# A change to a kernel

A Trainium2 kernel in Tile for eight cores. Each change is traced through the code before it is run; then its result is given, and at the end why.

## The inputs

From the reference program:

~~~python
D_MODEL = 1024
BATCH = 1
SEQ = 512
DEPTH = 1
CHUNK = 64
Q_BLOCK = 128
HEAD_DIM = 64
N_HEADS_DSA = 8
N_HEADS_SB = 8
IDX_HEADS = 8
IDX_DIM = 64
TOPK_MAX = 256
N_REL_BUCKETS = 32
REL_MAX_DIST = 128
D_FF = 2816
CONV_WIDTH = 3
LN_EPS = 1e-5
DEEPNORM_ALPHA = (2.0 * DEPTH) ** 0.25
DEEPNORM_BETA = (8.0 * DEPTH) ** -0.25
WIDTH_DSA = N_HEADS_DSA * HEAD_DIM
WIDTH_SB = N_HEADS_SB * HEAD_DIM
IN_SIZES = (WIDTH_DSA, WIDTH_DSA, WIDTH_DSA, IDX_HEADS * IDX_DIM, IDX_DIM, IDX_HEADS,
            WIDTH_SB, WIDTH_SB, WIDTH_SB, D_MODEL, D_MODEL)
N_IN = sum(IN_SIZES)
IN_OFFSETS = tuple(int(o) for o in np.cumsum(IN_SIZES)[:-1])
kernel_name = 'hybrid_dsa_stickbreak_convffn_deepnorm'
_drawn_inputs = setup_float32
def setup_float32(seed: int = 0) -> dict:
    key = jax.random.key(0)
    ks = jax.random.split(key, 16)
    f32 = jnp.float32
    nrm = lambda k, shape, scale: jax.random.normal(k, shape, f32) * scale
    return {
        'x': nrm(ks[0], (BATCH, SEQ, D_MODEL), 1.0),
        'rel_bias': nrm(ks[1], (N_REL_BUCKETS, N_HEADS_DSA), 0.5),
        'w_in': nrm(ks[2], (DEPTH, D_MODEL, N_IN), D_MODEL ** -0.5),
        'b_gates': nrm(ks[3], (DEPTH, 2, D_MODEL), 0.02),
        'w_branch_dsa': nrm(ks[4], (DEPTH, WIDTH_DSA, D_MODEL), WIDTH_DSA ** -0.5),
        'w_branch_sb': nrm(ks[5], (DEPTH, WIDTH_SB, D_MODEL), WIDTH_SB ** -0.5),
        'w_out': nrm(ks[6], (DEPTH, D_MODEL, D_MODEL), DEEPNORM_BETA * D_MODEL ** -0.5),
        'ln1_g': 1.0 + nrm(ks[7], (DEPTH, D_MODEL), 0.02),
        'ln1_b': nrm(ks[8], (DEPTH, D_MODEL), 0.02),
        'w_ffn_in': nrm(ks[9], (DEPTH, D_MODEL, 2 * D_FF), D_MODEL ** -0.5),
        'conv_w': nrm(ks[10], (DEPTH, CONV_WIDTH, D_FF), CONV_WIDTH ** -0.5),
        'conv_b': nrm(ks[11], (DEPTH, D_FF), 0.02),
        'w_ffn_out': nrm(ks[12], (DEPTH, D_FF, D_MODEL), DEEPNORM_BETA * D_FF ** -0.5),
        'ln2_g': 1.0 + nrm(ks[13], (DEPTH, D_MODEL), 0.02),
        'ln2_b': nrm(ks[14], (DEPTH, D_MODEL), 0.02),
    }
def setup_float32(seed=0):
    import zlib
    import numpy as np
    out = dict(_drawn_inputs(seed))
    spreads = {}
    factors = {'rel_bias': 2.856,
     'b_gates': 33.916,
     'ln1_g': 2.73,
     'ln1_b': 2.835,
     'conv_b': 8.0,
     'ln2_g': 7.491,
     'ln2_b': 7.867}
    for name, (base, spread) in spreads.items():
        noise = np.random.default_rng([zlib.crc32(name.encode()), seed]).standard_normal(out[name].shape)
        drawn = base * np.exp(spread * noise) if base else spread * noise
        out[name] = __import__('jax').numpy.asarray(drawn.astype(out[name].dtype))
    for name, factor in factors.items():
        out[name] = (out[name] * factor).astype(out[name].dtype)
    return out
def setup_inputs():
    return {k: jnp.asarray(v).astype(jnp.bfloat16) for k, v in setup_float32(0).items()}
~~~

## The kernel

This version passes the check below.

~~~python
import numpy as np
import ml_dtypes
import concourse.bass as bass
from concourse import mybir
from concourse.masks import make_identity
BF = mybir.dt.bfloat16
F32 = mybir.dt.float32
AF = mybir.ActivationFunctionType
ALU = mybir.AluOpType
AX = mybir.AxisListType
NEG = -1.0e30
ALPHA = 2.0 ** 0.25
EPS = 1e-5
ALL = [list(range(8))]
def input_shard_spec():
    return {}
def _bucket(rel):
    nb, max_exact = 16, 8
    side = np.where(rel > 0, nb, 0)
    n = np.abs(rel)
    nf = np.maximum(n, 1).astype(np.float32)
    large = max_exact + (
        np.log(nf / np.float32(max_exact)).astype(np.float32)
        / np.float32(np.log(128 / max_exact))
        * np.float32(nb - max_exact)
    ).astype(np.int32)
    large = np.minimum(large, nb - 1)
    return side + np.where(n < max_exact, n, large)
def _consts():
    bf = ml_dtypes.bfloat16
    p = np.arange(128)
    ident = (p[:, None] == p[None, :]).astype(np.float32)
    negtri = np.where(p[:, None] >= p[None, :], -1.0, 0.0)
    negones = np.full((128, 128), -1.0)
    diagneg = np.where(p[:, None] >= p[None, :], NEG, 0.0)
    keep = np.where(p[:, None] < p[None, :], 1.0, 0.0)
    e64 = ((p[:, None] % 64) == (p[None, :] % 64)).astype(np.float32)
    flip = (p[:, None] == (p[None, :] // 64) * 64 + 63 - p[None, :] % 64).astype(np.float32)
    cb = np.concatenate([ident, negtri, negones, diagneg, keep, e64, flip, e64 * (p[:, None] < 64), e64 * (p[:, None] >= 64)], 1).astype(bf)
    swap = (p[:, None] == (p[None, :] ^ 64)).astype(np.float32)
    cf = np.concatenate([swap, e64 / 1024.0, -e64 / 1024.0, np.full((128, 128), 1.0 / 1024.0)], 1).astype(np.float32)
    rel = np.arange(1024) - 511
    oh = (np.arange(32)[:, None] == _bucket(rel)[None, :]).astype(bf)
    s = np.arange(512)
    mrow = np.zeros((8, 3, 512), np.float32)
    for r in range(8):
        mrow[r, 0] = np.where(s >= 64 * (r + 1), NEG, 0.0)
        mrow[r, 1] = -(s // 16) * 16 * 2.0 ** -40
        mrow[r, 2] = -(s % 16) * 2.0 ** -40
    return cb, cf, oh, mrow.astype(bf)
def kernel(tc, ins, outs):
    nc = tc.nc
    out = outs[0][0]
    cb_np, cf_np, oh_np, mrow_np = _consts()
    cb_d = nc.inline_tensor(cb_np, name="cb_tab")
    cf_d = nc.inline_tensor(cf_np, name="cf_tab")
    oh_d = nc.inline_tensor(oh_np, name="oh_tab")
    mrow_d = nc.inline_tensor(mrow_np, name="mrow_tab")
    pid = nc.sync.partition_id()
    pida = nc.scalar.partition_id()
    x = ins["x"][0]
    w_in = ins["w_in"][0].rearrange("(a p) c -> p a c", p=128)
    with (
        tc.sbuf_pool(name="sb", bufs=1) as P,
        tc.psum_pool(name="ps", bufs=8) as PS,
        tc.tile_pool(name="dr", bufs=1, space=bass.MemoryType.DRAM) as DR,
    ):
        cnt = [0]
        def sb(shape, dt=BF, name=None, tag=None):
            cnt[0] += 1
            nm = name or f"t{cnt[0]}"
            return P.tile(shape, dt, name=nm, tag=tag or nm)
        def ps(shape, dt=F32, name=None):
            cnt[0] += 1
            return PS.tile(shape, dt, name=name or f"p{cnt[0]}", tag="ps")
        def mm(o, l, r, start, stop):
            nc.tensor.matmul(o, l, r, start=start, stop=stop)
        V, A, G, T, SY = nc.vector, nc.scalar, nc.gpsimd, nc.tensor, nc.sync
        ET = mybir.EngineType
        sched = tc.manual_schedule(engines={ET.PE, ET.Activation, ET.DVE, ET.Pool, ET.SP})
        sched.__enter__()
        zz = sb([128, 512], name="zz")
        V.memset(zz[:], 0.0)
        def warm(n):
            pw = ps([128, 512])
            for _ in range(n):
                mm(pw[:], zz[:, 0:128], zz[:], True, True)
        xin = sb([128, 4, 1024], name="xin", tag="TA")
        wkq = sb([128, 8, 136], name="wkq", tag="TJ")
        def xload(a):
            SY.dma_start(out=xin[:, a], in_=x[a * 128:(a + 1) * 128, :])
        xload(0)
        xload(1)
        SY.dma_start(out=wkq[:, :, 64:136], in_=w_in[:, :, 2048:2120])
        xload(2)
        pid = nc.sync.partition_id()
        SY.dma_start(out=wkq[:, :, 0:64], in_=w_in[:, :, bass.ds(pid * 64 + 1536, 64)])
        xload(3)
        ident = sb([128, 128], name="ident")
        make_identity(nc, ident[:])
        pidg = nc.gpsimd.partition_id()
        xo = sb([128, 512], name="xo")
        for h in range(2):
            SY.dma_start(out=xo[h * 64:(h + 1) * 64], in_=x[bass.ds(pid * 64, 64), h * 512:(h + 1) * 512])
        e64a = sb([128, 64], name="e64a")
        G.tensor_tensor(e64a[:], ident[:, 0:64], ident[:, 64:128], op=ALU.add)
        ones3 = sb([3, 64], name="ones3")
        G.memset(ones3[:], 1.0)
        cand = sb([128, 130], F32, name="cand")
        G.memset(cand[:, 129:130], -1.0e29)
        epst = sb([128, 1], F32, name="epst")
        G.memset(epst[:], EPS)
        mrow = sb([3, 512], name="mrow")
        G.dma_start(out=mrow[:], in_=mrow_d[bass.ds(pidg, 1)].rearrange("o a s -> (o a) s"))
        oh = sb([32, 576], name="oh")
        G.dma_start(out=oh[:], in_=oh_d[:, bass.ds(pidg * (-64) + 448, 576)])
        rb = sb([32, 8], name="rb")
        G.dma_start(out=rb[:], in_=ins["rel_bias"][:, :])
        wqk = {}
        for nm, off in (("q", 0), ("k", 512), ("v", 1024)):
            wqk[nm] = sb([128, 8, 2, 64], name=f"wp_{nm}")
            for j in range(2):
                if nm == "v":
                    continue
                SY.dma_start(out=wqk[nm][:, :, j], in_=w_in[:, :, bass.ds(pid * 64 + (off + 2120 * j), 64)])
        r1 = sb([18, 128], name="r1")
        G.dma_start(out=r1[0:8], in_=ins["ln1_g"][0].rearrange("(a p) -> a p", p=128))
        G.dma_start(out=r1[8:16], in_=ins["ln1_b"][0].rearrange("(a p) -> a p", p=128))
        G.dma_start(out=r1[16:18], in_=ins["b_gates"][0].rearrange("g (a p) -> (g a) p", p=128)[bass.ds(pidg * 2, 2), :])
        c1 = sb([4, 352], name="c1")
        G.dma_start(out=c1[0:3], in_=ins["conv_w"][0][:, bass.ds(pidg * 352, 352)])
        G.dma_start(out=c1[3:4], in_=ins["conv_b"][:, bass.ds(pidg * 352, 352)])
        us = sb([128, 3, 514], name="us", tag="TF")
        xT = sb([128, 8, 512], name="xT", tag="TC")
        kqa = ps([128, 384], name="kqa")
        kqb = ps([128, 128], name="kqb")
        def hold(i_, on):
            tc.add_manual_dep(
                i_.ins, on.ins.name,
                mybir.DependencyInfo(mybir.DependencyClass.Sync, mybir.DependencyReason.DATA),
                reason="hold",
            )
        def kq_mm(a):
            cs = slice(a * 128, (a + 1) * 128)
            for k in range(8):
                nc.tensor.matmul(kqa[:, cs] if a < 3 else kqb[:], wkq[:, k, 0:128], xT[:, k, cs], start=k == 0, stop=k == 7)
        warm(5)
        for a in range(4):
            pt0 = ps([128, 4, 128], BF)
            pt1 = ps([128, 4, 128], BF)
            for k in range(8):
                T.transpose((pt0, pt1)[k // 4][:, k % 4], xin[:, a, k * 128:(k + 1) * 128], ident[:])
            V.tensor_copy(xT[:, 0:4, a * 128:(a + 1) * 128], pt0[:])
            A.copy(xT[:, 4:8, a * 128:(a + 1) * 128], pt1[:])
            if a == 2:
                kq_mm(0)
                kq_mm(1)
        pt = ps([128, 4, 2, 64], BF)
        for c in range(4):
            T.transpose(pt[:, c], xo[:, c * 128:(c + 1) * 128], ident[:])
        kq_mm(2)
        xoT = sb([128, 2, 4, 2, 64], name="xoT")
        for j in range(2):
            V.tensor_copy(xoT[:, :, :, j], pt[:].rearrange("p c h t -> p h c t"))
        xoTk = xoT[:].rearrange("p h c j t -> p (h c) j t")
        kq_mm(3)
        qiT = sb([64, 512], name="qiT", tag="TM")
        A.copy(qiT[:, 0:384], kqa[0:64])
        qi_ev = A.copy(qiT[:, 384:512], kqb[0:64])
        cb = sb([128, 9, 128], name="cb")
        for j in range(2):
            i_ = SY.dma_start(out=wqk["v"][:, :, j], in_=w_in[:, :, bass.ds(pid * 64 + (1024 + 2120 * j), 64)])
            if j == 0:
                hold(i_, qi_ev)
        cbi = SY.dma_start(out=cb[:], in_=cb_d[:, :].rearrange("p (a b) -> p a b", a=9))
        negtri, negones, diagneg, keep, e64, flip, e64lo, e64hi = (cb[:, i] for i in range(1, 9))
        wg = sb([128, 8, 256], name="wg", tag="TF")
        SY.dma_start(out=wg[:], in_=w_in[:, :, bass.ds(pid * 256 + 3656, 256)])
        cf = sb([128, 4, 128], F32, name="cf")
        SY.dma_start(out=cf[:], in_=cf_d[:, :].rearrange("p (a b) -> p a b", a=4))
        wbs = sb([128, 4, 1024], name="wbs")
        wbs_s = ins["w_branch_sb"][0].rearrange("(a p) c -> p a c", p=128)
        for i in range(4):
            SY.dma_start(out=wbs[:, i], in_=wbs_s[:, i])
        qir = sb([128, 8, 64], name="qir")
        with tc.collective(replica_groups=ALL, shared_outs=[qir[64:128]], sems=1) as cc:
            (r,) = cc.sems
            n = cc.remote_dma_broadcast_einops(qir[64:128], qiT[:].rearrange("p (s t) -> p s t", s=8), remote_sem=r, rearrange="R p S t -> S p R t")
            cc.wait_inc(r, n, acquire=[qir[64:128]])
        kiT = sb([128, 512], name="kiT", tag="TI")
        V.tensor_copy(kiT[64:128, 0:384], kqa[64:128])
        V.tensor_copy(kiT[64:128, 384:512], kqb[64:128])
        wps = ps([128, 8])
        for k in range(8):
            mm(wps[:], xoTk[:, k].rearrange("p j t -> p (j t)"), wkq[:, k, 128:136], k == 0, k == 7)
        wsel = sb([128, 4], F32, name="wsel")
        V.tensor_copy(wsel[0:64], wps[0:64, 0:8:2])
        V.tensor_copy(wsel[64:128], wps[64:128, 1:8:2])
        sw = sb([128, 4, 64], name="sw")
        for p in range(4):
            G.tensor_scalar(sw[:, p], e64a[:], wsel[:, p:p + 1], 1.0, ALU.mult, ALU.mult)
        qT = sb([128, 512], name="qT")
        warm(3)
        pq = ps([128, 512])
        def q_mm(k):
            mm(pq[:], wqk["q"][:, k].rearrange("p j c -> p (j c)"), xT[:, k], k == 0, k == 7)
        rl = sb([128, 4, 512], name="rl", tag="TD")
        for p in range(4):
            dps = ps([128, 512])
            mm(dps[:], qir[64:128, 2 * p:2 * p + 2].rearrange("p h t -> p (h t)"), kiT[64:128], True, True)
            if p % 2 == 0:
                A.activation(rl[:, p], dps[:], AF.Relu)
            else:
                V.tensor_scalar(rl[:, p], dps[:], 0.0, None, ALU.max)
        for k in range(4):
            q_mm(k)
        scps = ps([128, 256])
        hsl = [slice(0, 64), slice(64, 128)]
        hcs = [slice(0, 256), slice(256, 512)]
        for h in range(2):
            mm(scps[hsl[h]], ones3[:], mrow[:, hcs[h]], True, False)
        for p in range(4):
            for h in range(2):
                mm(scps[hsl[h]], sw[:, p], rl[:, p, hcs[h]], False, p == 3)
        for k in range(4, 8):
            q_mm(k)
        A.activation(qT[:], pq[:], AF.Copy, scale=0.125)
        sc = sb([128, 256], F32, name="sc")
        V.tensor_copy(sc[:], scps[:])
        wk = sb([128, 256], F32, name="wkb")
        top = sb([128, 128], F32, name="top")
        src = sc
        for i in range(16):
            V.max(top[:, 8 * i:8 * i + 8], src[:])
            if i < 15:
                V.match_replace(wk[:], top[:, 8 * i:8 * i + 8], src[:], -3.0e38)
                src = wk
        vec = sb([8, 576], name="vec")
        for j in range(2):
            vps = ps([8, 288])
            mm(vps[:], rb[:], oh[:, j * 288:(j + 1) * 288], True, True)
            A.copy(vec[:, j * 288:(j + 1) * 288], vps[:])
        tl = sb([128, 1], name="tl")
        A.activation(tl[:], zz[:, 0:1], AF.Softplus)
        vecd = DR.tile([8, 576], BF, name="vecd")
        SY.dma_start(out=vecd[:], in_=vec[:])
        bias = sb([128, 4, 512], name="bias", tag="TE")
        vap = vecd[:]
        for h2 in range(2):
            SY.dma_start(
                out=bias[h2 * 64:(h2 + 1) * 64],
                in_=bass.AP(vap.tensor, h2 * 576, [[1, 64], [1152, 4], [1, 512]]),
            )
        kT = sb([128, 512], name="kT")
        pk = ps([128, 512])
        for k in range(8):
            mm(pk[:], wqk["k"][:, k].rearrange("p j c -> p (j c)"), xT[:, k], k == 0, k == 7)
        A.copy(kT[:], pk[:])
        pv = ps([128, 4, 128])
        for s in range(4):
            for k in range(8):
                mm(pv[:, s], xT[:, k, s * 128:(s + 1) * 128], wqk["v"][:, k].rearrange("p j c -> p (j c)"), k == 0, k == 7)
        va = sb([128, 4, 64], name="va")
        vs = sb([128, 4, 2, 64], name="vs")
        A.copy(va[:], pv[:, :, 0:64])
        qr = sb([64, 8, 64], name="qr")
        ek = sb([64, 8, 512], name="ek")
        ev = sb([128, 8, 4, 64], name="ev")
        with tc.collective(replica_groups=ALL, shared_outs=[qr[:], ek[:], ev[:]], sems=1) as cc:
            (r,) = cc.sems
            n = cc.remote_dma_broadcast_einops(qr[:], qT[0:64].rearrange("p (s t) -> p s t", s=8), remote_sem=r, rearrange="R p S t -> S p R t")
            n += cc.remote_dma_broadcast_einops(ek[:], kT[0:64], remote_sem=r, repeat="R p s -> S p R s")
            n += cc.remote_dma_broadcast_einops(ev[:], va[:], remote_sem=r, repeat="R p a d -> S p R a d")
            cc.wait_inc(r, n, acquire=[qr[:], ek[:], ev[:]])
        z01 = ps([128, 512])
        z13 = ps([128, 512])
        z2 = ps([128, 256])
        zt = [z01[:], z13[:, 0:384], z2[:], z13[:, 384:512]]
        L = [sb([128, 512 - 128 * j], name=f"L{j}") for j in range(4)]
        AT = [sb([128, 512 - 128 * j], name=f"AT{j}") for j in range(4)]
        kS, qS = kT[64:128], qT[64:128]
        for j in range(4):
            nc.tensor.matmul(zt[j], kS[:, j * 128:(j + 1) * 128], qS[:, j * 128:512], start=j < 3, stop=True, skip_group_check=True)
            nc.tensor.matmul(zt[j][:, 0:128], ident[:], diagneg, start=False, stop=True, skip_group_check=True)
        for j in (3, 2, 1, 0):
            A.activation(L[j][:], zt[j], AF.Softplus)
        A.activation(tl[:], zz[:, 0:1], AF.Exp)
        for j in range(2):
            A.copy(vs[:, :, j], pv[:, :, 64:128])
        ptr = ps([128, 18], BF)
        T.transpose(ptr[:], r1[:], ident[0:18, 0:18])
        cols = sb([128, 18], F32, name="cols")
        A.copy(cols[:], ptr[:])
        bg = sb([128, 2], F32, name="bg")
        A.mul(bg[:], cols[:, 16:18], 0.5)
        cvc = sb([128, 3, 4], F32, name="cvc")
        G.memset(cvc[:], 0.0)
        ptc = ps([128, 3, 4], BF)
        for i, m in enumerate((128, 128, 96)):
            T.transpose(ptc[0:m, i], c1[:, i * 128:i * 128 + m], ident[0:4, 0:4])
        A.copy(cvc[:, 0:2], ptc[:, 0:2])
        A.copy(cvc[0:96, 2], ptc[0:96, 2])
        gt = sb([128, 2, 512], name="gt")
        def gate(j):
            pg = ps([128, 512])
            for k in range(8):
                mm(pg[:], wg[:, k, j * 128:(j + 1) * 128], xT[:, k], k == 0, k == 7)
            A.activation(gt[:, j], pg[:], AF.Tanh, bias=bg[:, j:j + 1], scale=0.5)
        def sbacc(j):
            for jj in range(j + 1, 4):
                o = (jj - j) * 128
                nc.tensor.matmul(zt[j][:, o:], negones, L[jj][:], start=False, stop=False, skip_group_check=True)
            nc.tensor.matmul(zt[j], negtri, L[j][:], start=False, stop=True, skip_group_check=True)
            A.activation(AT[j][:], zt[j], AF.Exp)
        gate(0)
        sbacc(3)
        sbacc(2)
        gate(1)
        sbacc(1)
        sbacc(0)
        gr = sb([128, 8, 2, 64], name="gr")
        gta = gr[:, 0:4].rearrange("p r j t -> p (r j) t")
        gtb = gr[:, 4:8].rearrange("p r j t -> p (r j) t")
        lg = [ps([128, 512], name=f"lg{p}") for p in range(4)]
        for p in range(4):
            mm(lg[p][:], flip, bias[:, p], True, False)
        yps = ps([128, 512])
        for j in range(4):
            mm(yps[:, j * 128:512], vs[:, j].rearrange("p j d -> p (j d)"), AT[j][:], j == 0, j == 3)
        ysT = sb([128, 512], name="ysT", tag="TI")
        A.activation(ysT[:], yps[:], AF.Copy, scale=0.5)
        tps = ps([128, 128])
        mm(tps[:], cf[:, 0], top[:], True, True)
        for p in range(4):
            for h2 in range(2):
                mm(lg[p][h2 * 64:(h2 + 1) * 64], qr[:, 2 * p + h2], ek[:, 2 * p + h2], False, False)
        ysr = sb([128, 8, 64], name="ysr")
        with tc.collective(replica_groups=ALL, shared_outs=[gr[:], ysr[:]], sems=2) as cc:
            n = [
                cc.remote_dma_broadcast_einops(gr[:], gt[:].rearrange("p j (s t) -> p j s t", s=8), remote_sem=cc.sems[0], rearrange="R p j S t -> S p R j t"),
                cc.remote_dma_broadcast_einops(ysr[:], ysT[:].rearrange("p (s t) -> p s t", s=8), remote_sem=cc.sems[1], rearrange="R p S t -> S p R t"),
            ]
            cc.wait_inc(cc.sems[1], n[1], acquire=[ysr[:]])
            cc.wait_inc(cc.sems[0], n[0], acquire=[gr[:]])
        y2 = sb([128, 4, 64], name="y2")
        for h2 in range(2):
            sl = slice(h2 * 64, (h2 + 1) * 64)
            G.tensor_copy(y2[sl], ysr[sl, h2:8:2])
        bulk = []
        win = [3]
        def bload(dst, src_, on=None):
            i = SY.dma_start(out=dst, in_=src_)
            if on is not None:
                hold(i, on)
            if len(bulk) >= win[0]:
                tc.add_manual_dep(
                    i.ins, bulk[-win[0]].ins.name,
                    mybir.DependencyInfo(mybir.DependencyClass.Sync, mybir.DependencyReason.DATA),
                    reason="pace",
                )
            bulk.append(i)
        wbd = sb([128, 4, 1024], name="wbd", tag="TB")
        wbd_s = ins["w_branch_dsa"][0].rearrange("(a p) c -> p a c", p=128)
        for i in range(4):
            bload(wbd[:, i], wbd_s[:, i])
        wo = sb([128, 8, 1024], name="wo")
        wo_s = ins["w_out"][0].rearrange("(a p) c -> p a c", p=128)
        for i in range(8):
            bload(wo[:, i], wo_s[:, i])
        w1 = sb([128, 8, 2, 352], name="w1")
        w1_s = ins["w_ffn_in"][0].rearrange("(a p) c -> p a c", p=128)
        for i in range(4):
            for j in range(2):
                bload(w1[:, 2 * i:2 * i + 2, j], w1_s[:, 2 * i:2 * i + 2, bass.ds(pid * 352 + 2816 * j, 352)])
        lnb = {}
        for nm in ("ln1_g", "ln1_b", "ln2_g", "ln2_b"):
            lnb[nm] = sb([128, 512], name=nm + "r")
            ap = ins[nm][:]
            for h in range(2):
                bload(lnb[nm][h * 64:(h + 1) * 64], bass.AP(ap.tensor, h * 512, [[0, 64], [1, 512]]))
        w2 = sb([128, 3, 8, 1024], name="w2")
        w2_s = ins["w_ffn_out"][0].rearrange("(r f) c -> f r c", r=8)
        for i, m in enumerate((128, 128, 96)):
            for rr in range(8):
                if i == 0:
                    bload(w2[0:m, i, rr], w2_s[i * 128:i * 128 + m, rr])
        b64 = sb([128, 128], name="b64")
        G.memset(b64[:], 0.0)
        for h in range(2):
            G.memset(b64[h * 64:(h + 1) * 64, h * 64:(h + 1) * 64], 0.5)
        cw = sb([128, 3], F32, name="cw")
        G.tensor_tensor(cw[:], cvc[:, :, 0], cvc[:, :, 1], op=ALU.add)
        G.tensor_tensor(cw[:], cw[:], cvc[:, :, 2], op=ALU.add)
        bcol = sb([128, 8], name="bcol")
        G.tensor_copy(bcol[:], cols[:, 8:16])
        V.tensor_copy(cand[:, 127:128], top[:, 127:128])
        V.tensor_copy(cand[:, 128:129], tps[:, 127:128])
        V.tensor_tensor(cand[:, 0:127], top[:, 0:127], tps[:, 126::-1], op=ALU.min)
        thr2 = sb([128, 1], F32, name="thr2")
        V.reduce_max(thr2[:], cand[:], axis=AX.X)
        msk = sb([128, 256], name="msk")
        V.tensor_scalar(msk[:], sc[:], thr2[:], NEG, ALU.is_lt, ALU.mult)
        rps = ps([128, 512], name="rps")
        def rps_mm(m_, k, st, sp):
            for h in range(2):
                mm(rps[h * 64:(h + 1) * 64], m_[:, k], wo[:, k, h * 512:(h + 1) * 512], st, sp)
        nmx = sb([128, 4], F32, name="nmx")
        sm = sb([128, 4], F32, name="sm")
        rs = sb([128, 4], F32, name="rs")
        pr = sb([128, 4, 512], name="pr", tag="TD")
        pT = sb([128, 4, 4, 128], name="pT", tag="TE")
        yps2 = ps([128, 4, 64], name="yps2")
        for p in range(4):
            for h in range(2):
                mm(lg[p][:, h * 256:(h + 1) * 256], (e64lo, e64hi)[h], msk[:], False, h == 1)
        for p in range(4):
            V.tensor_reduce(nmx[:, p:p + 1], lg[p][:], AX.X, ALU.max, negate=True)
            A.activation(pr[:, p], lg[p][:], AF.Exp, bias=nmx[:, p:p + 1], accum_out=sm[:, p:p + 1])
        pyb = [ps([128, 4, 64]), ps([128, 4, 64])]
        for ds in range(8):
            for p in range(4):
                mm(pyb[ds // 4][:, ds % 4], wbs[:, p, ds * 128:(ds + 1) * 128], y2[:, p], p == 0, p == 3)
        mB = sb([128, 8, 64], name="mB", tag="TN0")
        ptp = []
        for p in range(4):
            ptp.append(ps([128, 4, 128], BF))
            for s in range(4):
                T.transpose(ptp[p][:, s], pr[:, p, s * 128:(s + 1) * 128], ident[:])
            if p == 2:
                V.scalar_tensor_tensor(mB[:, 0:4], gtb[:, 0:4], 1.0, pyb[0][:], ALU.add, ALU.mult)
            if p == 3:
                V.reciprocal(rs[:], sm[:])
                rsd = sb([128, 4, 64], name="rsd")
                V.tensor_tensor(
                    rsd[:],
                    bass.AP(e64a.tensor, e64a[:].offset, [e64a[:].ap[0], [0, 4], [1, 64]]),
                    bass.AP(rs.tensor, rs[:].offset, [rs[:].ap[0], [1, 4], [0, 64]]),
                    op=ALU.mult,
                )
            V.tensor_copy(pT[:, p], ptp[p][:])
        bcp = ps([128, 4, 64])
        bc = sb([128, 4, 64], F32, name="bc")
        yaT = sb([128, 4, 64], name="yaT")
        for p in range(4):
            for s in range(4):
                for h2 in range(2):
                    sl = slice(h2 * 64, (h2 + 1) * 64)
                    mm(yps2[sl, p], ev[:, 2 * p + h2, s], pT[:, p, s, sl], s == 0, s == 3)
            if p == 2:
                mm(bcp[:], b64[:], rsd[:], True, True)
                A.copy(bc[:], bcp[:])
        A.activation(tl[:], zz[:, 0:1], AF.Sqrt)
        V.tensor_tensor(yaT[:], yps2[:], bc[:], op=ALU.mult)
        V.scalar_tensor_tensor(mB[:, 4:8], gtb[:, 4:8], 1.0, pyb[1][:], ALU.add, ALU.mult)
        for k in range(2):
            rps_mm(mB, k, k == 0, False)
        mA = sb([128, 8, 64], name="mA", tag="TN1")
        for q in range(2):
            pya = ps([128, 4, 64])
            for d in range(4):
                ds = 4 * q + d
                for p in range(4):
                    mm(pya[:, d], wbd[:, p, ds * 128:(ds + 1) * 128], yaT[:, p], p == 0, p == 3)
            V.scalar_tensor_tensor(mA[:, 4 * q:4 * q + 4], gta[:, 4 * q:4 * q + 4], 1.0, pya[:], ALU.add, ALU.mult)
        for k in range(2, 8):
            rps_mm(mB, k, False, False)
        for k in range(8):
            rps_mm(mA, k, False, k == 7)
        MS = (128, 128, 96)
        pub = ps([128, 2, 3])
        ubc = sb([128, 2, 3], F32, name="ubc")
        def ub_mm(j):
            for i, m in enumerate(MS):
                for k in range(8):
                    mm(pub[0:m, j, i:i + 1], w1[:, k, j, i * 128:i * 128 + m], bcol[:, k:k + 1], k == 0, k == 7)
        r_ = sb([128, 512], F32, name="rsum", tag="TG")
        s1 = sb([128, 1], F32, name="s1")
        V.scalar_tensor_tensor(r_[:], xo[:], ALPHA, rps[:], ALU.mult, ALU.add, accum_out=s1[:])
        ub_mm(0)
        pm = ps([128, 1])
        mm(pm[:], cf[:, 2], s1[:], True, True)
        nmu = sb([128, 1], F32, name="nmu")
        V.tensor_copy(nmu[:], pm[:])
        xc = sb([128, 512], name="xc")
        V.tensor_scalar(xc[:], r_[:], nmu[:], None, ALU.add)
        junk = sb([128, 512], name="junk", tag="TH")
        sq = sb([128, 1], F32, name="sq")
        A.activation(junk[:], r_[:], AF.Square, bias=nmu[:], accum_out=sq[:])
        ub_mm(1)
        x1b = sb([128, 2, 4, 64], name="x1b", tag="TM")
        ptx = [ps([128, 2, 2, 64], BF), ps([128, 2, 2, 64], BF)]
        for c in range(4):
            T.transpose(ptx[c % 2][:, c // 2], xc[:, c * 128:(c + 1) * 128], ident[:])
        for h in range(2):
            for c in range(4):
                gc = cols[:, h * 4 + c:h * 4 + c + 1]
                if c % 2:
                    A.activation(x1b[:, h, c], ptx[1][:, c // 2, h], AF.Copy, scale=gc)
                else:
                    V.tensor_scalar(x1b[:, h, c], ptx[0][:, c // 2, h], gc, None, ALU.mult)
        warm(4)
        sqd = sb([128, 64], F32, name="sqd")
        V.tensor_scalar(sqd[:], e64a[:], sq[:], None, ALU.mult)
        pvar = ps([128, 65])
        mm(pvar[:, 0:64], cf[:, 3], sqd[:], True, True)
        mm(pvar[:, 64:65], cf[:, 1], sq[:], True, True)
        warm(4)
        sdv = sb([128, 65], F32, name="sdv")
        A.activation(sdv[:], pvar[:], AF.Sqrt, bias=epst[:])
        e1t = sb([128, 2, 8, 4, 64], name="e1t", tag="TC")
        e1 = [e1t[:, h] for h in range(2)]
        rsB = sb([128, 8, 64], F32, name="rsB")
        rsT = sb([128, 65], F32, name="rsT")
        with tc.collective(replica_groups=ALL, shared_outs=[e1[0], e1[1], rsB[:]], sems=3) as cc:
            n = [cc.remote_dma_broadcast_einops(e1[h], x1b[:, h], remote_sem=cc.sems[h], repeat="R p c t -> S p R c t") for h in range(2)]
            V.reciprocal(rsT[:], sdv[:])
            n.append(cc.remote_dma_broadcast_einops(rsB[:], rsT[:, 0:64], remote_sem=cc.sems[2], repeat="R p t -> S p R t"))
            for h, o_ in enumerate((e1[0], e1[1], rsB[:])):
                cc.wait_inc(cc.sems[h], n[h], acquire=[o_])
        x1r = sb([128, 512], F32, name="x1r")
        G.tensor_scalar(x1r[:], xc[:], rsT[:, 64:65], 1.0, ALU.mult, ALU.mult)
        G.tensor_tensor(x1r[:], x1r[:], lnb["ln1_g"][:], op=ALU.mult)
        G.tensor_tensor(x1r[:], x1r[:], lnb["ln1_b"][:], op=ALU.add)
        up = [ps([128, 512], name=f"up{i}") for i in range(3)]
        gp = [ps([128, 512], name=f"gp{i}") for i in range(3)]
        last_mm = [None]
        def ffn_in(i, h, j):
            m = MS[i]
            pp = (up, gp)[j]
            for c in range(4):
                k = h * 4 + c
                last_mm[0] = nc.tensor.matmul(pp[i][0:m], w1[:, k, j, i * 128:i * 128 + m], e1[h][:, :, c], start=k == 0, stop=k == 7)
        hg = sb([128, 3, 512], name="hg")
        gs = sb([128, 3, 512], name="gs")
        cv = sb([128, 3, 512], F32, name="cv", tag="TA")
        hT = [sb([128, 512], name=f"hT{i}", tag=f"TN{i}") for i in range(3)]
        hr = [sb([128, 8, 64], name=f"hr{i}") for i in range(3)]
        cvb = sb([128, 3], F32, name="cvb")
        rsv = rsB[:].rearrange("p r t -> p (r t)")
        A.activation(tl[:], zz[:, 0:1], AF.Gelu_apprx_tanh)
        def ev_u(i):
            m = MS[i]
            V.tensor_tensor(us[0:m, i, 2:514], up[i][0:m], rsv[0:m], op=ALU.mult)
            A.activation(cv[0:m, i], us[0:m, i, 0:512], AF.Copy, scale=cvc[0:m, i, 0:1])
        def cv_u(i):
            m = MS[i]
            V.scalar_tensor_tensor(cv[0:m, i], us[0:m, i, 1:513], cvc[0:m, i, 1:2], cv[0:m, i], ALU.mult, ALU.add)
            V.scalar_tensor_tensor(cv[0:m, i], us[0:m, i, 2:514], cvc[0:m, i, 2:3], cv[0:m, i], ALU.mult, ALU.add)
            A.activation(hg[0:m, i], cv[0:m, i], AF.Gelu_apprx_tanh, bias=cvb[0:m, i:i + 1])
        def do_g(i):
            m = MS[i]
            V.tensor_tensor(gs[0:m, i], gp[i][0:m], rsv[0:m], op=ALU.mult)
            V.scalar_tensor_tensor(hT[i][0:m], gs[0:m, i], ubc[0:m, 1, i:i + 1], hg[0:m, i], ALU.add, ALU.mult)
        A.copy(ubc[:, :, 0:2], pub[:, :, 0:2])
        A.copy(ubc[0:96, :, 2], pub[0:96, :, 2])
        for i, m in enumerate(MS):
            V.tensor_scalar(us[0:m, i, 0:2], zz[0:m, 0:2], ubc[0:m, 0, i:i + 1], None, ALU.subtract)
            V.scalar_tensor_tensor(cvb[0:m, i:i + 1], cw[0:m, i:i + 1], ubc[0:m, 0, i:i + 1], cvc[0:m, i, 3:4], ALU.mult, ALU.add)
        ffn_in(0, 0, 0)
        win[0] = 7
        for i2, m in ((1, 128), (2, 96)):
            for rr in range(8):
                bload(w2[0:m, i2, rr], w2_s[i2 * 128:i2 * 128 + m, rr], last_mm[0] if rr == 0 and i2 == 1 else None)
        ffn_in(1, 0, 0)
        ffn_in(0, 1, 0)
        ffn_in(1, 1, 0)
        ev_u(0)
        ffn_in(2, 0, 0)
        ev_u(1)
        cv_u(0)
        ffn_in(2, 1, 0)
        ev_u(2)
        cv_u(1)
        for i in range(3):
            ffn_in(i, 0, 1)
            ffn_in(i, 1, 1)
            do_g(i)
            if i == 0:
                cv_u(2)
        A.activation(tl[:], epst[:], AF.Sqrt)
        ops_ = ps([128, 512], name="ops")
        cc_ctx = tc.collective(replica_groups=ALL, shared_outs=[h_[0:m] for h_, m in zip(hr, MS)], sems=3)
        with cc_ctx as cc:
            def send(i):
                m = MS[i]
                n = cc.remote_dma_broadcast_einops(hr[i][0:m], hT[i][0:m].rearrange("p (s t) -> p s t", s=8), remote_sem=cc.sems[i], rearrange="R p S t -> S p R t")
                return n
            n0 = send(0)
            n1 = send(1)
            n2 = send(2)
            for i, (m, n) in enumerate(zip(MS, (n0, n1, n2))):
                cc.wait_inc(cc.sems[i], n, acquire=[hr[i][0:m]])
        for i, m in enumerate(MS):
            for rr in range(8):
                for h in range(2):
                    mm(ops_[h * 64:(h + 1) * 64], hr[i][0:m, rr], w2[0:m, i, rr, h * 512:(h + 1) * 512], i == 0 and rr == 0, i == 2 and rr == 7)
        r2 = sb([128, 512], F32, name="r2")
        st = sb([128, 2], F32, name="st")
        V.scalar_tensor_tensor(r2[:], x1r[:], ALPHA, ops_[:], ALU.mult, ALU.add, accum_out=st[:, 0:1])
        A.activation(junk[:], r2[:], AF.Square, accum_out=st[:, 1:2])
        pm2 = ps([128, 2])
        mm(pm2[:], cf[:, 1], st[:], True, True)
        mu2 = sb([128, 2], F32, name="mu2")
        V.tensor_copy(mu2[:], pm2[:])
        tv = sb([128, 1], F32, name="tv")
        V.scalar_tensor_tensor(tv[:], mu2[:, 0:1], mu2[:, 0:1], mu2[:, 1:2], ALU.mult, ALU.subtract)
        sd = sb([128, 1], F32, name="sd")
        A.activation(sd[:], tv[:], AF.Sqrt, bias=epst[:], scale=-1.0)
        rstd = sb([128, 1], F32, name="rstd")
        t2 = sb([128, 512], F32, name="t2", tag="TG")
        V.scalar_tensor_tensor(t2[:], r2[:], mu2[:, 0:1], lnb["ln2_g"][:], ALU.subtract, ALU.mult)
        V.reciprocal(rstd[:], sd[:])
        yo = sb([128, 512], name="yo", tag="TH")
        V.scalar_tensor_tensor(yo[:], t2[:], rstd[:], lnb["ln2_b"][:], ALU.mult, ALU.add)
        fin = sb([128, 8, 512], name="fin", tag="TA")
        with tc.collective(replica_groups=ALL, shared_outs=[fin[:]], sems=1) as cc:
            (r,) = cc.sems
            n = cc.remote_dma_broadcast_einops(fin[:], yo[:], remote_sem=r, repeat="R p d -> S p R d")
            cc.wait_inc(r, n, acquire=[fin[:]])
        o_v = out.rearrange("(r t) d -> t r d", r=8)
        for h in range(2):
            (SY if h == 0 else A).dma_start(out=o_v[:, :, h * 512:(h + 1) * 512], in_=fin[h * 64:(h + 1) * 64])
        sched.__exit__(None, None, None)
~~~

## The check

Each version is built for the chip and then run in the instruction-level simulator with its race detector on. The run must end, and the outputs must be finite and agree with the reference within bounds. A version can fail by a data race, a semaphore race, a deadlock, NaN or inf, wrong values, a read of memory that it has not written, or a refusal by the build. The simulator fills memory that was never written with NaN and refuses most reads of bytes that still belong to an earlier tile. Tile gives a tile its slot at its first write; tiles of one tag take their slots in the order in which the code first writes them, while other ready work may be reordered; a deadlock over slots is found when the kernel is built.

## Change 1, to the kernel above

~~~diff
--- before.py
+++ after.py
@@ -3,6 +3,7 @@
 import concourse.bass as bass
 from concourse import mybir
 from concourse.masks import make_identity
+from concourse.replica_groups import CoreAddress, get_dma_mask_from_physical, logical_to_physical_core_id
 BF = mybir.dt.bfloat16
 F32 = mybir.dt.float32
 AF = mybir.ActivationFunctionType
@@ -199,6 +200,8 @@
         sw = sb([128, 4, 64], name="sw")
         for p in range(4):
             G.tensor_scalar(sw[:, p], e64a[:], wsel[:, p:p + 1], 1.0, ALU.mult, ALU.mult)
+        fin = sb([128, 8, 512], name="fin", tag="TA")
+        G.memset(fin[:], 0.0)
         qT = sb([128, 512], name="qT")
         warm(3)
         pq = ps([128, 512])
@@ -532,7 +535,7 @@
                 last_mm[0] = nc.tensor.matmul(pp[i][0:m], w1[:, k, j, i * 128:i * 128 + m], e1[h][:, :, c], start=k == 0, stop=k == 7)
         hg = sb([128, 3, 512], name="hg")
         gs = sb([128, 3, 512], name="gs")
-        cv = sb([128, 3, 512], F32, name="cv", tag="TA")
+        cv = sb([128, 3, 512], F32, name="cv", tag="TB")
         hT = [sb([128, 512], name=f"hT{i}", tag=f"TN{i}") for i in range(3)]
         hr = [sb([128, 8, 64], name=f"hr{i}") for i in range(3)]
         cvb = sb([128, 3], F32, name="cvb")
@@ -612,11 +615,21 @@
         V.reciprocal(rstd[:], sd[:])
         yo = sb([128, 512], name="yo", tag="TH")
         V.scalar_tensor_tensor(yo[:], t2[:], rstd[:], lnb["ln2_b"][:], ALU.mult, ALU.add)
-        fin = sb([128, 8, 512], name="fin", tag="TA")
         with tc.collective(replica_groups=ALL, shared_outs=[fin[:]], sems=1) as cc:
             (r,) = cc.sems
-            n = cc.remote_dma_broadcast_einops(fin[:], yo[:], remote_sem=r, repeat="R p d -> S p R d")
-            cc.wait_inc(r, n, acquire=[fin[:]])
+            for arm in tc.SwitchCoreId([ET.Pool], n=128):
+                rank = arm.logical % 8
+                me = logical_to_physical_core_id(arm.logical, 0)
+                to = logical_to_physical_core_id(arm.logical - rank, 0)
+                peer = CoreAddress.from_physical(to)
+                mask = get_dma_mask_from_physical(me, to)
+                cc.remote_dma(fin[:, rank], yo[:], remote_sem=r, pid=peer.pnc, routing_id=peer.rid, dma_engine_mask=mask)
+                if rank == 0:
+                    tot = 0
+                    for q in range(8):
+                        src_ = logical_to_physical_core_id(arm.logical + q, 0)
+                        tot += bin(get_dma_mask_from_physical(src_, me)).count("1")
+                    cc.wait_inc(r, tot, acquire=[fin[:]])
         o_v = out.rearrange("(r t) d -> t r d", r=8)
         for h in range(2):
             (SY if h == 0 else A).dma_start(out=o_v[:, :, h * 512:(h + 1) * 512], in_=fin[h * 64:(h + 1) * 64])
~~~

### Trace

1. Hunks in diff order.
 - Import: `CoreAddress`, `get_dma_mask_from_physical`, `logical_to_physical_core_id` come in.
 - After the `sw` loop: `fin` `[128, 8, 512]` BF, tag TA, is declared early, and Pool runs `G.memset(fin[:], 0.0)`.
 - `cv` `[128, 3, 512]` F32 moves from tag TA to tag TB.
 - End: the late `fin` tile goes. The `remote_dma_broadcast_einops` of `yo` and its unconditional `wait_inc` are replaced by a 128-arm `SwitchCoreId` on Pool, with one `cc.remote_dma` per arm and a `wait_inc` only where `rank == 0`.

2. Slot TA. The pool has `bufs=1`, so one slot per tag. Formerly the order was `xin`, `cv`, `fin`; now it is `xin`, `fin`. `xin` is 4*1024*2 = 8192 bytes per partition, `fin` 8*512*2 = 8192, so the slot keeps its size. Could the memset hit bytes still read from `xin`? The last reads of `xin` are the transposes `T.transpose((pt0, pt1)[k // 4][:, k % 4], xin[:, a, ...], ident[:])` at a = 3, k = 7, and the memset must wait for them through the release of `xin`. Those transposes depend on loads, on `ident` and on PSUM slots, none of which needs an instruction behind the memset on Pool. `ident` comes from `make_identity`, far ahead of it. No cycle.

3. Slot TB. `wbd` is 4*1024*2 = 8192 bytes and `cv` is 3*512*4 = 6144, so the slot stays at 8192. The first write of `wbd` is `bload(wbd[:, i], wbd_s[:, i])`; the first write of `cv` is the `A.activation(cv[0:m, i], ...)` in `ev_u(0)`. Between them `wbd` is last read by `mm(pya[:, d], wbd[:, p, ...], yaT[:, p], ...)` with q = 1, d = 3, p = 3. Is that read upstream of `cv`? `mA` comes from `pya`, `rps` from `mA`, then `r_`, `xc`, `x1b`, `e1`, `up[0]`, `us`, `cv`. The data chain itself puts the read first, and Tile's release wait covers it too. Only two tiles carry TB.

4. The memset on Pool. A Pool memset of an SBUF tile is an operation that the Trainium skill lists for GpSimd, and bf16 in SBUF breaks no rule. Its neighbours are the `sw` multiplies before it and later Pool work on other tiles. It delays the Pool instructions behind it.

5. The new send, by arm.
 - Arm 0: `rank` = 0, `me` = `to`, destination `fin[:, 0]` on the core itself.
 - Arm 3: `rank` = 3, target logical 0, destination `fin[:, 3]`.
 - Arm 7: `rank` = 7, target logical 0, destination `fin[:, 7]`.
 - Arm 8 begins another group with target logical 8; it is not taken with eight cores numbered 0 to 7.
 - Shapes: `fin[:, rank]` is `[128, 512]` BF and `yo[:]` is `[128, 512]` BF, so there is no cast. The eight slices are disjoint, 1024 bytes each per partition.

6. Can a peer's write land on core 0 before its memset, or before the slot leaves `xin`? `shared_outs=[fin[:]]` still names the whole tile, so the collective still knows what remote cores write. The memset precedes it by the whole kernel: each `yo` depends on earlier collectives that every core joined. The ready handshake itself is inside the builder and not printed; the printed interface gives it the buffer.

7. Semaphore on core 0. For `rank == 0`, `tot` sums `bin(mask).count("1")` over q = 0..7 with source `arm.logical + q` and target `me`. Each sender's mask is computed from the same pair (`me` of the sender, `to` = core 0), so the eight terms match the eight sends, the self-send included. The Trainium skill says that each participating DMA engine posts a +1 for its share, so counting mask bits is a plausible total; the exact increment of `cc.remote_dma` is not printed. No other send in the code names this `r`.

8. Cores 1 to 7. No arm sends to them, and their arms contain no `wait_inc`. So no wait hangs for want of increments. Could `wait_inc` accumulate over the sixteen rank-0 arms in the trace? Arm 0 is first, so core 0 would wait for the first total either way. How the builder merges waits across arms is not printed and is not held against the version.

9. Removed block. The old lines filled `fin` on every core: `repeat="R p d -> S p R d"` sent each `yo` to all eight destinations, and `cc.wait_inc(r, n, acquire=[fin[:]])` ran on each. Now only core 0 gets data. What do the others then hold in `fin`? Its only local writer is `G.memset(fin[:], 0.0)`, and no remote write targets logical 1 to 7. Even their own `yo` goes only to core 0.

10. Output store. `o_v = out.rearrange("(r t) d -> t r d", r=8)` and the two stores `(SY if h == 0 else A).dma_start(out=o_v[..., h * 512:(h + 1) * 512], in_=fin[h * 64:(h + 1) * 64])` stay outside the switch and run on every core. On core 0, slice r = 3 holds rows 192 to 255 from rank 3, and the 512 by 1024 output is complete. On core 5, both stores write zeros over all 512 rows. The memset does close the question of unwritten bytes: every byte stored is written, so no NaN arises.

11. Are zeros acceptable there? The kernel takes `outs[0][0]` on each core and `input_shard_spec` returns `{}`; no printed line declares that only core 0 holds the result, and the passing code filled all eight copies. The reference output is a layernorm scaled by `ln2_g` with a factor 7.491, far from zero. Which cores' outputs are compared is left out; if core 0 alone were read, the data flow of steps 5 to 7 would give right values.

12. Weighing. Slots, space, shapes and the count on core 0 trace clean. The certain effect on every schedule is that seven of eight cores store an all-zero output: finite and wrong. Nothing earlier stops the run, apart from unseen handling of a wait inside an arm. The forecast is wrong values, with considerable doubt because a check of core 0 alone would accept this gather.

Verdict before the run: it gives wrong values (chance of passing: 39 in 100).

### Result

The version passed the check.

## Why change 1 passed

A near version read memory that it had not written, or went out of bounds:

~~~text
concourse.bass_interp.WorkerFailure: Worker process crashed during simulation: 2 (exit code 1), 3 (exit code 1), 4 (exit code 1), 5 (exit code 1), 8 (exit code 1)
Worker 2 raised RuntimeError: Attempt to read data for sbuf tensor fin_1104 (id: 120) accessed memory that's potentially conflicting with
- xin_110 (line 73, id: 7)
- cv_926 (line 73, id: 104)
(The other workers' errors
~~~

From that version to this one:

~~~diff
--- before.py
+++ after.py
@@ -201,4 +201,6 @@
         for p in range(4):
             G.tensor_scalar(sw[:, p], e64a[:], wsel[:, p:p + 1], 1.0, ALU.mult, ALU.mult)
+        fin = sb([128, 8, 512], name="fin", tag="TA")
+        G.memset(fin[:], 0.0)
         qT = sb([128, 512], name="qT")
         warm(3)
@@ -534,5 +536,5 @@
         hg = sb([128, 3, 512], name="hg")
         gs = sb([128, 3, 512], name="gs")
-        cv = sb([128, 3, 512], F32, name="cv", tag="TA")
+        cv = sb([128, 3, 512], F32, name="cv", tag="TB")
         hT = [sb([128, 512], name=f"hT{i}", tag=f"TN{i}") for i in range(3)]
         hr = [sb([128, 8, 64], name=f"hr{i}") for i in range(3)]
@@ -614,5 +616,4 @@
         yo = sb([128, 512], name="yo", tag="TH")
         V.scalar_tensor_tensor(yo[:], t2[:], rstd[:], lnb["ln2_b"][:], ALU.mult, ALU.add)
-        fin = sb([128, 8, 512], name="fin", tag="TA")
         with tc.collective(replica_groups=ALL, shared_outs=[fin[:]], sems=1) as cc:
             (r,) = cc.sems
~~~

On seven of the eight cores no send ever writes `fin`: each arm targets `arm.logical - rank`, logical 0 in this run. Yet every core executes the two stores that read `fin`. The line that keeps this safe is `G.memset(fin[:], 0.0)`, which writes the whole tile locally.

The near version had no such write. Its `fin` shared tag TA with `xin` and `cv`, and the message names both as the tiles that the read of `fin` conflicted with. The rule is the check's own: most reads of bytes that still belong to an earlier tile are refused.

Writing `fin` early in the one slot of TA would have left `cv` waiting for a tile read only at the end, while that read depends on `cv`; `tag="TB"` removes this, after the last read of `wbd` (not run).

The wait inside `if rank == 0` also holds. By default `wait_inc` only declares a count and executes nothing, inside a switch arm too; the output stores after the join wait for the largest announced total, and the join pads the arms without an announcement. Core 0 therefore stores after its counts arrive, and the others do not hang.

The zero copies on the other cores did not fail the check, so it likely does not compare them.

On a chip. No chip run of this version is shown, and a pass in the simulator leaves that open.

The trace in hindsight. Step 12 went wrong. Step 11 rightly left open which cores are compared, noting only that "the passing code filled all eight copies"; step 12 still called the stored zeros wrong and forecast wrong values. What the old broadcast did is not a requirement. No printed line asks for eight copies, and which cores are compared is not printed either; the gather to one rank, with a memset for the rest, traced clean.

Step 8 is also incomplete: cores 1 to 7 are not free of waits because their arms lack `wait_inc`. Their stores after the join take the largest total, met by padding. The remark in step 8 that core 0 would wait for the first total is false: its stores after the join also wait for the largest total over the arms.

Step 9 rightly found that the memset is the only local writer, and step 10 that no NaN arises. Step 2 covered the early slot, but no step asked why `cv` had to leave TA once `fin` was written early.

To carry over. When a broadcast becomes a gather to one core while every core still reads the buffer, look for a local write of that buffer on the cores that receive nothing, and check which later tiles its earlier first write would block on the same tag.
